# A change to a kernel

A Trainium2 kernel in raw Bass. Each change is traced through the code before it is run; then its result is given, and at the end why.

## The inputs

From the reference program:

~~~python
D_MODEL = 2048
BATCH = 1
SEQ = 256
DEPTH = 1
HEAD_DIM = 128
N_HEADS = D_MODEL // HEAD_DIM
MIX_W = N_HEADS * HEAD_DIM
A_HEADS = 3 * N_HEADS // 8
C_HEADS = N_HEADS // 4
B_HEADS = N_HEADS - A_HEADS - C_HEADS
A_W = A_HEADS * HEAD_DIM
B_W = B_HEADS * HEAD_DIM
C_W = C_HEADS * HEAD_DIM
DIL_PATTERNS = ((128, 1), (512, 4), (2048, 16))
BAND_BLK = 128
NSA_KV = 2
NSA_GROUP = B_HEADS // NSA_KV
KV_W = NSA_KV * HEAD_DIM
CMP_LEN = 32
CMP_STRIDE = 16
SLC_LEN = 64
SLC_TOPN = 8
NSA_WINDOW = 512
FORCE = 1e4
MOBA_BLK = 256
MOBA_TOPK = 3
GATHER_QBLK = 16
REL_BUCKETS = 32
REL_MAX_DIST = 1024
PEER_HEADS = 8
PEER_NKEYS = 128
PEER_EXPERTS = PEER_NKEYS * PEER_NKEYS
PEER_DQ = 256
PEER_TOPK = 16
PEER_TOKBLK = 128
PLE_DIM = 256
EPS = 1e-6
PROJ_SPLITS = (A_W, A_W, A_W, B_W, KV_W, KV_W, KV_W, KV_W, KV_W, KV_W, 3 * B_HEADS, C_W, C_W, C_W)
PROJ_COLS = sum(PROJ_SPLITS)
PROJ_BOUNDS = tuple(int(c) for c in np.cumsum(PROJ_SPLITS)[:-1])
_drawn_inputs = setup_inputs
def setup_inputs(seed: int = 0) -> dict:
    key = jax.random.key(seed)
    k = jax.random.split(key, 20)
    f32 = jnp.float32
    def nrm(kk, shape, scale):
        return jax.random.normal(kk, shape, f32) * scale
    return {
        'x': nrm(k[0], (BATCH, SEQ, D_MODEL), 1.0),
        'p': nrm(k[1], (DEPTH, BATCH, SEQ, PLE_DIM), 1.0),
        'ln_mix': 1.0 + nrm(k[2], (DEPTH, D_MODEL), 0.02),
        'w_in': nrm(k[3], (DEPTH, D_MODEL, PROJ_COLS), D_MODEL ** -0.5),
        'cmp_wk': nrm(k[4], (DEPTH, CMP_LEN, HEAD_DIM, HEAD_DIM), (CMP_LEN * HEAD_DIM) ** -0.5),
        'cmp_wv': nrm(k[5], (DEPTH, CMP_LEN, HEAD_DIM, HEAD_DIM), (CMP_LEN * HEAD_DIM) ** -0.5),
        'cmp_pos': nrm(k[6], (DEPTH, CMP_LEN, HEAD_DIM), 0.1),
        'out_norm': 1.0 + nrm(k[7], (DEPTH, MIX_W), 0.02),
        'w_out': nrm(k[8], (DEPTH, MIX_W, D_MODEL), MIX_W ** -0.5),
        'rel_bias': nrm(k[9], (REL_BUCKETS, N_HEADS), 0.5),
        'ln_ffn': 1.0 + nrm(k[10], (DEPTH, D_MODEL), 0.02),
        'peer_wq': nrm(k[11], (DEPTH, D_MODEL, PEER_HEADS * PEER_DQ), D_MODEL ** -0.5),
        'peer_keys': nrm(k[12], (DEPTH, PEER_HEADS, 2, PEER_NKEYS, PEER_DQ // 2), (PEER_DQ // 2) ** -0.5),
        'peer_u': nrm(k[13], (DEPTH, PEER_EXPERTS, D_MODEL), D_MODEL ** -0.5),
        'peer_v': nrm(k[14], (DEPTH, PEER_EXPERTS, D_MODEL), PEER_HEADS ** -0.5),
        'ln_ple': 1.0 + nrm(k[15], (DEPTH, D_MODEL), 0.02),
        'ple_gate': nrm(k[16], (DEPTH, D_MODEL, D_MODEL), D_MODEL ** -0.5),
        'ple_proj': nrm(k[17], (DEPTH, PLE_DIM, D_MODEL), PLE_DIM ** -0.5),
        'ln_final': 1.0 + nrm(k[18], (D_MODEL,), 0.02),
    }
def setup_inputs(seed=0):
    import zlib
    import numpy as np
    out = dict(_drawn_inputs(seed))
    spreads = {}
    factors = {'out_norm': 2.83, 'ln_ffn': 8.617, 'ln_ple': 64.0, 'ln_final': 8.126}
    for name, (base, spread) in spreads.items():
        noise = np.random.default_rng([zlib.crc32(name.encode()), seed]).standard_normal(out[name].shape)
        drawn = base * np.exp(spread * noise) if base else spread * noise
        out[name] = __import__('jax').numpy.asarray(drawn.astype(out[name].dtype))
    for name, factor in factors.items():
        out[name] = (out[name] * factor).astype(out[name].dtype)
    return out
~~~

## The kernel

This version passes the check below. Parts that the changes do not touch are left out, as marked.

~~~python
import math
import numpy as np
import concourse.bass as bass
from concourse import mybir
SEQ, D, HD = 256, 2048, 128
P = 128
TT = SEQ // P
KT = D // P
A_H, B_H, C_H, KV = 6, 6, 4, 2
NH = A_H + B_H + C_H
GROUP = B_H // KV
GATES = 3 * B_H
CMP_LEN, CMP_STRIDE = 32, 16
NCMP = (SEQ - CMP_LEN) // CMP_STRIDE + 1
# ... lines 15 to 17 left out
BUCKETS, MAX_DIST = 32, 1024
EPS = 1e-6
# ... lines 20 to 22 left out
QA, KA, VA = 0, A_H, 2 * A_H
QB = 3 * A_H
KC, VC = QB + B_H, QB + B_H + KV
KS, VS, KW, VW = VC + KV, VC + 2 * KV, VC + 3 * KV, VC + 4 * KV
QC = VW + KV
KCC, VCC = QC + C_H, QC + 2 * C_H
UNITS = VCC + C_H
GATE_COL = QC * P
V_GROUPS = {u // 2 for u in (*range(VA, VA + A_H), *range(VS, VS + KV), *range(VW, VW + KV), *range(VCC, VCC + C_H))}
IN_ORDER = [KC // 2, VC // 2, *range(QB // 2, KC // 2), KS // 2, VS // 2, KW // 2, VW // 2,
            *[(u + 2 * n) // 2 for n in range(A_H // 2) for u in (QA, KA, VA)],
            QC // 2, KCC // 2, QC // 2 + 1, KCC // 2 + 1, VCC // 2, VCC // 2 + 1]
AT_GROUP = {g: n for n, g in enumerate(IN_ORDER)}
Q_UNIT = [*range(QA, QA + A_H), *range(QB, QB + B_H), *range(QC, QC + C_H)]
SQ_UNIT = [*range(KA, KA + A_H), *range(KS, KS + B_H), *range(KCC, KCC + C_H)]
CHUNK_K, CHUNK_C = 8, 256
XP, XK = 4, 4
WQ_K, WQ_RING = 8, 4
WQ_PER = KT // WQ_K
RING = 4
# ... lines 43 to 51 left out
TOKB = 4
RLEN = 384
# ... lines 54 to 81 left out
class Steps:
    def __init__(self, eng, sem):
        self.eng, self.sem, self.n, self.base = eng, sem, 0, 0
    def did(self, ins):
        ins.then_inc(self.sem, 1)
        self.n += 1
    def wait(self):
        self.eng.wait_ge(self.sem, self.base + self.n)
    def wait_apart(self):
        self.wait()
        self.eng.nop(nofuse=True)
    def enter(self, turn, per_turn):
        self.before, self.per_turn = self.n, per_turn
# ... lines 95 to 98 left out
def build(nc, x, p, ln_mix, w_in, cmp_wk, cmp_wv, cmp_pos, out_norm, w_out, rel_bias, ln_ffn,
# ... lines 100 to 104 left out
    def at(name, offset, shape, dt=fp32):
        return nc.alloc_sbuf_tensor_at(name, shape, dt, offset=base + offset)
    def placer(start):
        cursor = [start]
        def place(name, shape, dt=fp32):
            o = cursor[0]
            cursor[0] += -(-int(np.prod(shape[1:])) * size[dt] // 32) * 32
            return at(name, o, shape, dt)
        return place, cursor
    KB = 1024
# ... lines 115 to 123 stand in the diff
    raw = [at(f"raw{r}", (40 + 8 * r) * KB, [P, CHUNK_K, CHUNK_C]) for r in range(RING)]
    whi = [at(f"whi{b}", (72 + 8 * b) * KB, [P, CHUNK_K, CHUNK_C], f32r) for b in range(2)]
    wlo = [at(f"wlo{b}", (88 + 8 * b) * KB, [P, CHUNK_K, CHUNK_C], f32r) for b in range(2)]
    xthi = at("xthi", 104 * KB, [P, KT, SEQ], f32r)
    xtlo = at("xtlo", 120 * KB, [P, KT, SEQ], f32r)
    pr = at("pr", 136 * KB, [P, UNITS, SEQ])
    o_att = 0
    sc = [at(f"sc{b}", o_att + b * 1536, [P, RLEN]) for b in range(2)]
    pb = [at(f"pb{b}", o_att + 3072 + b * 1536, [P, RLEN]) for b in range(3)]
    gatest = at("gatest", o_att + 3072, [GATES, SEQ])
    pts = [at(f"pts{b}", o_att + 7680 + b * 1536, [P, RLEN]) for b in range(2)]
    wcmp = [at("wk_cmp", 136 * KB, [P, CMP_LEN, HD]), at("wv_cmp", 172 * KB, [P, CMP_LEN, HD])]
    orms = at("orms", 184 * KB, [P, 3, SEQ])
    wqraw = [at(f"wqraw{r}", (40, 48, 56, 152)[r] * KB, [P, WQ_K, CHUNK_C]) for r in range(WQ_RING)]
# ... lines 138 to 173 left out
    tabl = place("tabl", [BUCKETS + 2, NH + RLEN])
# ... lines 175 to 192 left out
    ident = place("ident", [P, P])
    ones = place("ones", [P, P])
    posn = at("posn", 200 * KB + 1024, [CMP_LEN, HD])
    ongn = at("ongn", 200 * KB + 1536, [NH, HD])
    gainn = at("gainn", 200 * KB + 2048, [2 * KT, HD])
# ... lines 198 to 212 left out
    rstd = place("rstd", [P, TT])
# ... lines 214 to 225 left out
    gmix = place("gmix", [P, KT])
# ... lines 227 to 231 left out
    bank = [banks[:, b, :] for b in range(8)]
    X_BANKS = [(4, 8), (0, 4)]
    iotap = bank[2][:, 0:NKEYS]
    v_blocks = [slice(sum(VCOLS[:b]), sum(VCOLS[:b + 1])) for b in range(VBLK)]
    xps = [banks[:, a:b, :].rearrange("p b c -> p (b c)") for a, b in X_BANKS]
    rsmall = nc.dram_tensor("bias_of_heads", (1, NH * RLEN), fp32, kind="Internal").ap()
    rdram = nc.dram_tensor("bias_by_distance", (P, NH * RLEN), fp32, kind="Internal").ap()
    ppdram = nc.dram_tensor("p_projected", (P, TT, D), fp32, kind="Internal").ap()
    def sem(name):
        return nc.alloc_semaphore(name)
# ... lines 242 to 249 stand in the diff
    norms = ["mix", "ffn", "ple", "fin"]
    norm_sq = {n: sem(f"{n}_squared") for n in norms[:3]}
    norm_root = {n: sem(f"{n}_root") for n in norms[:3]}
    norm_done = {n: sem(f"{n}_normed") for n in norms}
    tr_done = {n: sem(f"{n}_transposed") for n in norms[1:3]}
    tr_hi = {n: sem(f"{n}_xthi") for n in norms[:3]}
    tr_lo = {n: sem(f"{n}_xtlo") for n in ("mix", "ple")}
    stages = ["in", "out", "wq", "gate"]
    landed = [sem(f"weights_landed{r}") for r in range(RING)]
    hi_ready = {s: sem(f"{s}_whi") for s in stages if s != "wq"}
    lo_ready = {s: sem(f"{s}_wlo") for s in stages if s != "wq"}
    mm_done = {s: sem(f"{s}_products") for s in stages}
    evac = {s: sem(f"{s}_evacuated") for s in stages}
    NG = {"in": UNITS * P // CHUNK_C, "out": D // CHUNK_C, "wq": D // CHUNK_C, "gate": D // CHUNK_C}
    TURNS_BEFORE = {s: sum(NG[t] // 2 for t in stages[:n]) for n, s in enumerate(stages)}
    small_tr, small_sb = sem("small_transposed"), sem("small_copied")
    r_mm, r_sb, r_out, bias_in = sem("r_mm"), sem("r_sb"), sem("r_out"), sem("bias_in")
    r_small = sem("r_small")
    gate_hi, gate_lo, gate_mm, gate_sig = sem("gate_hi"), sem("gate_lo"), sem("gate_mm"), sem("gate_sig")
    gate_tr, gate_sb, cmp_tr = sem("gates_transposed"), sem("gates_copied"), sem("cmp_values_transposed")
    xcmp_ready, cmp_mm, cmp_sb = sem("xcmp_ready"), sem("cmp_mm"), sem("cmp_sb")
# ... lines 271 to 300 left out
    CALLS = calls()
# ... lines 302 to 306 left out
    GATE_AT, GATE_TR_AT, CMP_AT, CMP_TR_AT = 3, 5, (12, 13, 15, 17), (18, 19)
# ... lines 308 to 329 left out
    WIDE_BANKS = {"out": [(0, 1), (4, 5)], "gate": [(0, 1), (3, 4)]}
    def wide(chunk_tile):
        return chunk_tile[:, :, :].rearrange("p (a b) c -> p a (b c)", b=2)
    def group_sum(stage, g):
        n, h = divmod(g, 2)
        if n < WIDE_TURNS:
            a = WIDE_BANKS[stage][n % 2][0]
            return banks[:, a:a + TT, h * CHUNK_C:(h + 1) * CHUNK_C]
        return bank[WIDE_BANKS[stage][n % 2][h]][:, :].rearrange("p (t c) -> p t c", t=TT)
    def products_for(g):
        return RING * (g // 2 + 1) if g // 2 < WIDE_TURNS else 2 * g + 2
    def weights_of(stage):
        return {"in": w_in, "out": w_out, "gate": ple_gate}[stage]
    block = nc.Block()
# ... lines 344 to 352 stand in the diff
                wide_view = w[0].rearrange("(h k q) c -> q h k c", q=P, k=CHUNK_K // 2)
                def turn(i, peeled, narrow=False):
                    for r in range(RING):
                        if not peeled:
                            sp.wait_ge(lo_ready[stage], i * RING + r - RING + 1)
                        elif after:
                            sp.wait_ge(lo_ready[after], 2 * NG[after] - RING + r + 1)
                        col = (2 * i + r // 2) * CHUNK_C
                        if stage == "gate" and not peeled:
                            sp.nop(nofuse=True)
                        if narrow:
                            sp.dma_start(raw[r][:, :, :], view[:, r % 2, :, bass.ds(col, CHUNK_C)])\
                                .then_inc(landed[r], 16)
                        else:
                            sp.dma_start(wide(raw[r]), wide_view[:, r, :, bass.ds(2 * i * CHUNK_C, 2 * CHUNK_C)])\
                                .then_inc(landed[r], 16)
# ... lines 369 to 375 left out
                for i in range(1, ngroups // 2):
                    turn(i, False, narrow=i >= WIDE_TURNS)
            for n in range(IN_CHUNKS):
                g, half, r = IN_ORDER[n // 2], n % 2, n % RING
                if n >= RING:
# ... lines 381 to 388 stand in the diff
                if n in CMP_LOAD_AT:
                    kv, part = divmod(CMP_LOAD_AT.index(n), 2)
                    ls = slice(part * CMP_LEN // 2, (part + 1) * CMP_LEN // 2)
                    if kv == 1 and part == 0:
                        sp.wait_ge(gate_mm, 1)
# ... lines 394 to 401 left out
            sp.dma_start(gain[:, :], ln_ffn[0:1, :].partition_broadcast(P)).then_inc(gain_in, 16)
# ... lines 403 to 407 left out
            for j in range(WQ_PER * NG["wq"]):
                slot = j % WQ_RING
                if j < WQ_RING:
                    sp.wait_ge(lo_ready["out"], 2 * NG["out"] - RING + j + 1)
                if j >= WQ_RING:
                    sp.wait_ge(mm_done["wq"], j - WQ_RING + 1)
                if j == WQ_RING + 2:
                    sp.wait_ge(norm_done["ffn"], 1 + 4 * TT)
                    pproj_load(1)
                sp.dma_start(wqraw[slot][:, :, :], wq_packed[:, j, :, :]).then_inc(landed[slot], 16)
            sp.wait_ge(norm_done["ffn"], 1 + 4 * TT)
            sp.wait_ge(mm_done["wq"], WQ_PER * NG["wq"])
# ... lines 420 to 440 left out
            sp.dma_start(gain[:, :], ln_final[None, :].partition_broadcast(P)).then_inc(gain_in, 16)
# ... lines 442 to 448 left out
        def _(pool):
            pool.memset(ident[:, :], 0.0).then_inc(pool_step, 1)
            pool.memset(valid[:, :], 1.0).then_inc(pool_step, 1)
            pool.memset(ones[:, :], 1.0).then_inc(const_ready, 1)
            pool.iota(iota[:, :], [[1, NKEYS]], base=0, channel_multiplier=0,
                      allow_small_or_imprecise_dtypes=True).then_inc(const_ready, 1)
            pool.wait_ge(pool_step, 2)
            pool.affine_select(out=ident[:, :], in_=ident[:, :], compare_op=ALU.not_equal, fill=1.0, base=0,
                               pattern=[[-1, P]], channel_multiplier=1).then_inc(const_ready, 1)
            pool.affine_select(out=valid[:, :], in_=valid[:, :], compare_op=ALU.is_ge, fill=0.0,
                               base=-(CMP_LEN - 1), pattern=[[0, 1]], channel_multiplier=1).then_inc(const_ready, 1)
            pool.dma_start(tabl[:, NH:], table[:, NH:]).then_inc(small_in, 16)
            pool.dma_start(tabl[BUCKETS:, 0:NH], table[BUCKETS:, 0:NH]).then_inc(small_in, 16)
            pool.dma_start(tabl[0:BUCKETS, 0:NH], rel_bias).then_inc(small_in, 16)
# ... lines 463 to 561 left out
            pool.wait_ge(mm_done["out"], 2 * NG["out"])
# ... lines 563 to 568 left out
            pool.wait_ge(mm_done["wq"], WQ_PER * NG["wq"])
# ... lines 570 to 596 left out
            def weigh_hots(i, m):
# ... lines 598 to 600 left out
                pool.tensor_tensor(hot2[1][m][:, :, :], hot2[1][m][:, :, :],
                                   tsl[1][:, 2, bass.ds(TOKB * q, TOKB)][:, :, None].broadcast_to([P, TOKB, NKEYS]),
                                   ALU.mult).then_inc(weighted, 1)
# ... lines 604 to 620 left out
            pool.wait_ge(gain_in, 48)
            for g in range(NG["gate"] - 1):
                pool.wait_ge(ple_added, g + 1)
                cols = slice(g * CHUNK_C, (g + 1) * CHUNK_C)
                pool.tensor_tensor(xn[:, :, cols], hres[:, :, cols],
                                   gain[:, None, cols].broadcast_to([P, TT, CHUNK_C]), ALU.mult).then_inc(gained, 1)
# ... lines 627 to 634 stand in the diff
                    act.wait_ge(mm_done[stage], RING * turn + r - 1)
                act.copy(whi[r % 2][:, :, :], raw[r][:, :, :]).then_inc(hi_ready[stage], 1)
            def run(stage, take, presplit=0, beside_first=None, beside=None, after_splits=None):
                def turn(i, peeled, last=False):
                    if not peeled or presplit < 1:
                        split_hi(stage, i, 0, peeled)
                    if not peeled and take:
                        take(2 * i - 1, 1)
                    if not peeled or presplit < 2:
                        split_hi(stage, i, 1, peeled)
# ... lines 645 to 648 left out
                    split_hi(stage, i, 2, peeled)
                    if take:
                        take(2 * i, 0)
                    split_hi(stage, i, 3, peeled)
                turns = NG[stage] // 2
                turn(0, True)
                with act.Fori(1, turns - 1) as i:
                    turn(i, False)
                turn(turns - 1, False, last=True)
                if after_splits:
# ... lines 659 to 690 stand in the diff
                act.wait_ge(s_biased, 2 * c + 2)
                if c >= 3:
                    act.wait_ge(s_pt, c - 2)
                for tt, cols in ((0, slice(0, w0)), (1, slice(w0, w))):
                    act.activation(pb[c % 3][:, cols], sc[c % 2][:, cols], ACT.Exp, bias=negmax[c % 2][:, tt:tt + 1],
                                   accum_out=zsum[c % 2][:, tt:tt + 1]).then_inc(s_prob, 1)
            def copy_pt(c):
# ... lines 698 to 700 left out
                rows_, w = (P, RLEN) if CALLS[c][5] == "full" else (NCMP, SEQ)
                act.copy(pts[c % 2][0:rows_, 0:w], bank[4][0:rows_, 0:w]).then_inc(s_pts, 1)
            def head_out(c):
                h = LAST[c]
                act.wait_ge(s_pv, c + 1)
                act.copy(pr[:, Q_UNIT[h], :], bank[6 + HEAD_ORD[h] % 2][:, 0:SEQ]).then_inc(s_ot, 1)
                if not A_H <= h < A_H + B_H:
                    square(h)
            def square(h):
                act.wait_ge(s_ot, HEAD_ORD[h] + 1)
                act.activation(pr[:, SQ_UNIT[h], :], pr[:, Q_UNIT[h], :], ACT.Square).then_inc(g_sq, 1)
            def group_root(n):
                m = Y_ORDER.index(n)
                act.wait_ge(g_root, m + 1)
                act.activation(orms[:, n, :], orms[:, n, :], ACT.Sqrt).then_inc(g_rstd, 1)
            def y_high(n):
                m = Y_ORDER.index(n)
# ... lines 718 to 735 stand in the diff
                    copy_pt(CALL_AT[j - 1])
                if j == SQUARE_B_AT:
                    for h in range(*GROUPS[2]):
                        square(h)
                if j - 2 in CALL_AT and CALL_AT[j - 2] in LAST:
# ... lines 741 to 744 left out
            act.wait_ge(mm_done["in"], IN_CHUNKS)
            y_high(2)
            split_hi("out", 0, 1, True)
            group_root(1)
            split_hi("out", 0, 2, True)
            y_high(1)
            def rows_hi(g):
                act.wait_ge(tr_done["ffn"], g + 1)
                for u in range(2):
                    k = 2 * g + u
                    act.activation(xf[:, k, :], bank[2 + g % 2][:, u * SEQ:(u + 1) * SEQ], ACT.Copy,
                                   scale=gaint[:, 0, k:k + 1]).then_inc(tr_hi["ffn"], 1)
            def row_squares(g):
                act.wait_ge(evac["out"], g + 1)
                if g >= 4:
                    act.wait_ge(norm_sq["ffn"], TT * (g - 3))
                cols = slice(g * CHUNK_C, (g + 1) * CHUNK_C)
                for tt in range(TT):
                    act.activation(fsq[g % 4][:, tt, :], hres[:, tt, cols], ACT.Square,
                                   accum_out=ssqs[:, tt, g:g + 1]).then_inc(norm_sq["ffn"], 1)
# ... lines 765 to 782 left out
            def take_queries(g):
                act.wait_ge(mm_done["wq"], WQ_PER * (g + 1))
                if g >= 4:
                    act.wait_ge(sc_mm, g - 3)
                act.copy(qt[:, g % 4, :, :], bank[g % 2][:, :].rearrange("p (u t) -> p u t", u=2)).then_inc(evac["wq"], 1)
            def take_scores(g):
                act.wait_ge(sc_mm, g + 1)
                for tt in range(TT):
                    act.activation(scores[:, tt * PEER_H + g, :, :],
                                   bank[2 + g % 2][:, 2 * tt * NKEYS:2 * (tt + 1) * NKEYS].rearrange("p (c k) -> p c k", c=2),
                                   ACT.Copy, scale=rstd[:, tt:tt + 1]).then_inc(sc_sb, 1)
# ... lines 794 to 804 left out
            def copy_x(tt):
                act.copy(xps[tt][:, :], xn[:, tt, :]).then_inc(x_copied, 1)
            def copy_first_x():
                act.wait_ge(kt_sb, 4)
                act.wait_ge(norm_done["ffn"], 1 + 4)
# ... lines 810 to 865 left out
            def tile0_hots(q, m, peeled):
# ... lines 867 to 879 left out
                for a in range(TOKB):
                    act.activation(h[1][:, a, :], h[1][:, a, :], ACT.Copy,
                                   scale=tsl[0][:, 2, bass.ds(TOKB * q + a, 1)]).then_inc(hot_ready, 1)
# ... lines 883 to 912 left out
            def v_halves(i, r, peeled=False):
# ... lines 914 to 923 left out
                act.copy(vhi[r % 2][:, :], vraw[r % VRING][:, :]).then_inc(vhi_ready, 1)
# ... lines 925 to 933 left out
            for n, blk in enumerate(T_BLOCKS):
                for j in range(2):
                    act.wait_ge(tr_done["ple"], 2 * n + j + 1)
                    for u in range(2):
                        k = 4 * blk + 2 * j + u
                        act.activation(xthi[:, k, :], bank[T_BANKS[n % 2][j]][:, u * SEQ:(u + 1) * SEQ], ACT.Copy,
                                       scale=gaint[:, 1, k:k + 1]).then_inc(tr_hi["ple"], 1)
            act.wait_ge(v_used, TT * SLOTS)
            act.wait_ge(sums_added, TT * VBLK)
            for tt in range(TT):
                act.activation(squares[:, tt, :], hres[:, tt, :], ACT.Square, accum_out=ssq[:, tt:tt + 1])\
                    .then_inc(norm_sq["ple"], 1)
            act.wait_ge(norm_root["ple"], 1)
            act.activation(rstd[:, :], ssq[:, :], ACT.Sqrt).then_inc(norm_root["ple"], 1)
            act.wait_ge(norm_done["ple"], 1)
# ... lines 949 to 953 left out
            def sigmoid_out(group, parity):
                act.wait_ge(mm_done["gate"], products_for(group))
# ... lines 956 to 958 left out
                for tt in range(TT):
                    cols = slice(tt * CHUNK_C, (tt + 1) * CHUNK_C)
                    act.activation(sig[parity][:, cols], group_sum("gate", group)[:, tt, :], ACT.Sigmoid, scale=rstd[:, tt:tt + 1])\
                        .then_inc(evac["gate"], 1)
# ... lines 963 to 971 left out
            act.activation(zsum[0][:, 0:1], ones[:, 0:1], ACT.Sqrt)
# ... lines 973 to 975 left out
            act.activation(rstd[:, :], ssq[:, :], ACT.Sqrt).then_inc(fin_root, 1)
            act.wait_ge(norm_done["fin"], 1)
            act.wait_ge(gained, NG["gate"] - 1)
            for tt in range(TT):
                act.mul(xn[:, tt, 0:D // 2], xn[:, tt, 0:D // 2], rstd[:, tt:tt + 1]).then_inc(fin_done[0], 1)
        @block.vector
        def _(dve):
            st = Steps(dve, dve_step)
            def norm_piece(name, b):
# ... lines 985 to 1026 stand in the diff
                dve.tensor_copy(ongt[:, :], bank[6][:, CMP_LEN:CMP_LEN + NH]).then_inc(small_sb, 1)
                dve.tensor_copy(gaint[:, :, :], bank[6][:, CMP_LEN + NH:CMP_LEN + NH + 2 * KT]
                                .rearrange("p (n k) -> p n k", n=2)).then_inc(small_sb, 1)
                dve.wait_ge(r_mm, 1)
                dve.tensor_copy(rvec[:, :], bank[7][0:NH, 0:RLEN]).then_inc(r_sb, 1)
                dve.wait_ge(gate_hi, 1)
                dve.tensor_tensor(wglo[:, :, :], wg[:, :, :], wghi[:, :, :].bitcast(fp32), ALU.subtract)\
                    .then_inc(gate_lo, 1)
            def in_lo(n):
                dve.wait_ge(hi_ready["in"], n + 1)
                dve.tensor_tensor(wlo[n % 2][:, :, :], raw[n % RING][:, :, :], whi[n % 2][:, :, :].bitcast(fp32),
                                  ALU.subtract).then_inc(lo_ready["in"], 1)
            def biased(c):
# ... lines 1040 to 1053 left out
                st.wait()
# ... lines 1055 to 1057 left out
            def normalise(c):
# ... lines 1059 to 1062 left out
                st.wait()
                if gate is not None:
                    st.did(dve.tensor_tensor(r[:, :], r[:, :], gates[:, :, gate], ALU.mult))
                    st.wait()
                if kind == "cmp":
                    st.did(dve.tensor_tensor(r[:, 0:1], r[:, 0:1], valid[:, :], ALU.mult))
                    st.wait()
# ... lines 1070 to 1081 left out
            def scale_heads(n):
                st.wait()
                for h in range(*GROUPS[n]):
                    o = pr[:, Q_UNIT[h], :]
                    dve.scalar_tensor_tensor(out=o, in0=o, scalar=ongt[:, h:h + 1], in1=orms[:, n, :],
                                             op0=ALU.mult, op1=ALU.mult).then_inc(y_ready, 1)
            def y_both(n):
                a, b = GROUPS[n]
                dve.wait_ge(mm_done["in"], IN_CHUNKS)
                dve.wait_ge(y_ready, sum(GROUPS[k][1] - GROUPS[k][0] for k in Y_ORDER[:Y_ORDER.index(n) + 1]))
                st.did(dve.tensor_copy(xthi[:, a:b, :], heads(n, Q_UNIT)))
                st.wait()
                dve.tensor_tensor(xtlo[:, a:b, :], heads(n, Q_UNIT), xthi[:, a:b, :].bitcast(fp32),
                                  ALU.subtract).then_inc(y_lo, 1)
            def y_low(n):
                a, b = GROUPS[n]
                dve.wait_ge(y_hi, (2, 1).index(n) + 1)
                dve.tensor_tensor(xtlo[:, a:b, :], heads(n, Q_UNIT), xthi[:, a:b, :].bitcast(fp32),
                                  ALU.subtract).then_inc(y_lo, 1)
            def out_lo(j):
# ... lines 1102 to 1116 stand in the diff
                    normalise(CALL_AT[j])
                if j == GATE_TR_AT:
                    dve.wait_ge(gate_tr, 1)
                    dve.tensor_copy(gates[:, :, :], bank[7][:, SEQ:SEQ + TT * GATES].rearrange("p (t g) -> p t g", t=TT))\
                        .then_inc(gate_sb, 1)
                    dve.wait_ge(gate_sb, 1)
                if j == CMP_AT[-1]:
                    dve.wait_ge(cmp_mm, 1)
# ... lines 1125 to 1150 left out
            def add_mixer(group, parity):
                dve.wait_ge(mm_done["out"], products_for(group))
# ... lines 1153 to 1155 left out
                dve.tensor_tensor(hres[:, :, cols], hres[:, :, cols],
                                  group_sum("out", group), ALU.add).then_inc(evac["out"], 1)
# ... lines 1158 to 1363 left out
            def add_ple(group, parity):
# ... lines 1365 to 1368 left out
                st.wait()
                dve.tensor_tensor(hres[:, :, cols], hres[:, :, cols], g, ALU.add).then_inc(ple_added, 1)
            def run_gate():
                stage = "gate"
                def split_lo(i, r):
                    dve.wait_ge(hi_ready[stage], RING * i + r + 1)
                    dve.tensor_tensor(wlo[r % 2][:, :, :], raw[r][:, :, :], whi[r % 2][:, :, :].bitcast(fp32),
                                      ALU.subtract).then_inc(lo_ready[stage], 1)
                dve.wait_ge(lo_ready[stage], 1)
# ... lines 1378 to 1392 left out
            st.wait()
            dve.tensor_scalar(ssq[:, :], ssq[:, :], 1.0 / D, EPS, ALU.mult, ALU.add).then_inc(fin_root, 1)
            dve.wait_ge(fin_root, 2)
            dve.reciprocal(rstd[:, :], rstd[:, :]).then_inc(norm_done["fin"], 1)
            dve.wait_ge(norm_done["fin"], 1)
            dve.wait_ge(gained, NG["gate"] - 1)
            for tt in range(TT):
                early, late = slice(D // 2, D - CHUNK_C), slice(D - CHUNK_C, D)
                dve.scalar_tensor_tensor(out=xn[:, tt, late], in0=hres[:, tt, late], scalar=rstd[:, tt:tt + 1],
                                         in1=gain[:, late], op0=ALU.mult, op1=ALU.mult).then_inc(fin_done[1], 1)
# ... lines 1403 to 1405 left out
        def _(pe):
            def wide_chunk(stage, i, r):
                pe.wait_ge(lo_ready[stage], RING * i + r + 1)
                if stage == "gate" and i == 0 and r == RING // 2:
                    pe.wait_ge(tr_lo["ple"], KT)
                if r == 0 and i >= 2:
                    pe.wait_ge(evac[stage], 2 * (i - 1) * (TT if stage == "gate" else 1))
# ... lines 1413 to 1422 left out
                last.then_inc(mm_done[stage], 1)
            def chunk(stage, i, r):
                acc = bank[WIDE_BANKS[stage][i % 2][r // 2]]
                pe.wait_ge(lo_ready[stage], RING * i + r + 1)
                if r == 0:
                    pe.wait_ge(evac[stage], 2 * (i - 1) * (TT if stage == "gate" else 1))
                for k in range(CHUNK_K):
                    kk = r % 2 * CHUNK_K + k
                    for u in range(2):
                        cols = slice(u * P, (u + 1) * P)
                        start = r % 2 == 0 and k == 0 and u == 0
                        stop = r % 2 == 1 and k == CHUNK_K - 1
                        hi, lo = whi[r % 2], wlo[r % 2]
                        dst = acc[:, u * SEQ:(u + 1) * SEQ]
                        parts = [(xthi[:, kk, cols], hi[:, k, :]), (xthi[:, kk, cols], lo[:, k, :]),
                                 (xtlo[:, kk, cols], hi[:, k, :])]
                        for n, (a, b) in enumerate(parts):
# ... lines 1440 to 1465 stand in the diff
                    pe.wait_ge(evac["in"], n - 1)
                for k in range(CHUNK_K):
# ... lines 1468 to 1475 stand in the diff
                            parts = [(xthi[:, kk, cols], hi[:, k, :]), (xthi[:, kk, cols], lo[:, k, :]),
                                     (xtlo[:, kk, cols], hi[:, k, :])]
                        else:
                            parts = [(hi[:, k, cols], xthi[:, kk, :]), (hi[:, k, cols], xtlo[:, kk, :]),
                                     (lo[:, k, cols], xthi[:, kk, :])]
                        for m, (a, b) in enumerate(parts):
                            last = pe.matmul(acc[:, u * SEQ:(u + 1) * SEQ], a, b,
                                             start=half == 0 and k == 0 and u == 0 and m == 0,
                                             stop=half == 1 and k == CHUNK_K - 1 and m == 2, skip_group_check=True)
                last.then_inc(mm_done["in"], 1)
            def gate_products():
# ... lines 1487 to 1492 left out
                last.then_inc(gate_mm, 1)
            def transpose_gates():
                pe.wait_ge(gate_sig, 1)
# ... lines 1496 to 1499 left out
            def compress(part):
# ... lines 1501 to 1509 left out
                if part == CMP_PARTS - 1:
                    last.then_inc(cmp_mm, 1)
# ... lines 1512 to 1522 left out
            def projected(*units):
                pe.wait_ge(evac["in"], max(AT_GROUP[u // 2] for u in units) + 1)
            def add_squares(n, h):
                a, b = GROUPS[n]
                if h > a and (n == 2 or n == 0 and h < a + 4):
                    return
                if n != 1 and h == a:
                    pe.wait_ge(sq_added, Y_ORDER.index(n) + 1)
                else:
                    pe.wait_ge(g_sq, HEAD_ORD[h] + 1)
                if h == a and n != 2:
                    pe.wait_ge(g_root, Y_ORDER.index(n))
                last = pe.matmul(bank[5][:, 0:SEQ], ones[:, :], pr[:, SQ_UNIT[h], :], start=h == a, stop=n == 2 or h == b - 1)
                if n == 2 or h == b - 1:
                    last.then_inc(g_sum, 1)
# ... lines 1538 to 1567 left out
            def values(c):
# ... lines 1569 to 1578 left out
                if kind == "full":
                    pe.matmul(dst[:, 0:SEQ], pr[:, v, 0:P], pt[:, 0:SEQ], start=first, stop=False,
                              skip_group_check=True)
                    last = pe.matmul(dst[:, P:SEQ], pr[:, v, P:SEQ], pt[:, SEQ:RLEN], start=False, stop=final,
                                     skip_group_check=True)
                else:
                    pe.matmul(dst[:, 0:P], vcm[0:NCMP0, v, :], pt[0:NCMP0, 0:P], start=False, stop=False,
                              skip_group_check=True)
                    last = pe.matmul(dst[:, P:SEQ], vcm[0:NCMP, v, :], pt[0:NCMP, P:SEQ], start=False, stop=final,
                                     skip_group_check=True)
                last.then_inc(s_pv, 1)
# ... lines 1590 to 1597 stand in the diff
                    compress(CMP_AT.index(j))
                if j == CMP_TR_AT[0]:
                    transpose_compressed()
                if j == CMP_TR_AT[1]:
                    transpose_compressed_values()
                if j in CALL_AT:
# ... lines 1604 to 1616 left out
            pe.wait_ge(evac["in"], NG["in"])
            pe.wait_ge(y_lo, 1)
            def transpose_rows(g):
                pe.wait_ge(evac["out"], g + 1)
                if g >= 2:
                    pe.wait_ge(tr_hi["ffn"], 2 * (g - 1))
# ... lines 1623 to 1648 left out
            def key_scores(g):
                pe.wait_ge(evac["wq"], g + 1)
# ... lines 1651 to 1660 left out
            for g in range(NG["wq"]):
                acc = bank[g % 2]
                for r in range(WQ_PER):
                    slot = (WQ_PER * g + r) % WQ_RING
                    pe.wait_ge(landed[slot], 16 * (TURNS_BEFORE["wq"] + g // 2 + 1))
                    if g == 0 and r == 0:
                        pe.wait_ge(evac["out"], NG["out"])
                    if g >= 2 and r == 0:
                        pe.wait_ge(evac["wq"], g - 1)
# ... lines 1670 to 1809 left out
~~~

## The check

Each version is built for the chip and then run in the instruction-level simulator with its race detector on. The run must end, and the outputs must be finite and agree with the reference within bounds. A version can fail by a data race, a semaphore race, a deadlock, NaN or inf, wrong values, a read of memory that it has not written, or a refusal by the build. The simulator fills memory that was never written with NaN and refuses most reads of bytes that still belong to an earlier tile. The race detector takes semaphore waits and drains, with what follows from them, as order. Queue order serves between TensorE's matmuls and transposes, except in the row-tile case below; on another engine it does not order a compute instruction's write after an earlier compute instruction's read, whatever the distance. It also counts as data races, when nothing orders them, two engines on one PSUM bank and 32-partition quadrant, reads included; two matmuls from different row tiles of one tiling mode into one bank and quadrant; and two Pool instructions in which different Q7 cores both read or both write the same 16 partitions, the cores being counted from each operand's start partition. A wait on an engine's compute instruction covers its earlier compute instructions. Most reads of SBUF or PSUM bytes last written under another tensor's name are refused, padding included.

## Change 1, to the kernel above

~~~diff
--- before.py
+++ after.py
@@ -115,9 +115,8 @@
     hres = at("hres", 0, [P, TT, D])
     xn = at("xn", 16 * KB, [P, TT, D])
     xraw = at("xraw", 0, [P, KT, SEQ])
-    xnt = at("xnt", 16 * KB, [P, KT, SEQ])
     xsq = at("xsq", 136 * KB, [P, KT, SEQ])
-    rstdb = at("rstdb", 184 * KB, [P, SEQ])
+    rstdb = at("rstdb", 198 * KB + 512, [P, SEQ])
     xpart = at("xpart", 186 * KB, [P, XP, XK // 2, SEQ])
     gain = at("gain", 32 * KB, [P, D])
     bias = at("bias", 16 * KB, [P, NH, RLEN])
@@ -242,8 +241,9 @@
     dve_step, pool_step = sem("dve_step"), sem("pool_step")
     const_ready = sem("const_ready")
     xt_in = [sem(f"x_transposed_in{p}") for p in range(XP)]
-    xt_ss, half_lo = sem("xt_square_sums"), sem("first_half_low")
-    xt_part = sem("xt_square_parts")
+    xt_ss, half_hi, half_lo = sem("xt_square_sums"), sem("first_halves_high"), sem("first_halves_low")
+    half_in = [sem(f"first_half_in{n}") for n in range(2)]
+    xt_part, rstd_tr, gate_scaled = sem("xt_square_parts"), sem("rstd_transposed"), sem("gates_scaled")
     x_in, small_in, keys_in = sem("x_in"), sem("small_in"), sem("keys_in")
     wg_in, wcmp_in, pproj_in = sem("wg_in"), sem("wcmp_in"), sem("pproj_in")
     gain_in = sem("gain_in")
@@ -344,9 +344,13 @@
     with block:
         @block.sync
         def _(sp):
+            sp.dma_start(gmix[:, :], gmix_in).then_inc(gain_in, 16)
             for c in range(XP):
                 sp.dma_start(xraw[:, c * XK:(c + 1) * XK, :], xt[:, c * XK:(c + 1) * XK, :]).then_inc(xt_in[c], 16)
-            sp.dma_start(gmix[:, :], gmix_in).then_inc(gain_in, 16)
+                n, h = divmod(c, 2)
+                col = IN_ORDER[n // 2] * CHUNK_C
+                sp.dma_start(raw[n][:, h * XK:(h + 1) * XK, :], w_in[0, c * XK * P:(c + 1) * XK * P, col:col + CHUNK_C]
+                             .rearrange("(k q) c -> q k c", q=P)).then_inc(landed[n] if h else half_in[n], 16)
             def stream(stage, ngroups, after=None, between=None):
                 w = weights_of(stage)
                 view = w[0].rearrange("(h k q) c -> q h k c", q=P, k=CHUNK_K)
@@ -381,8 +385,9 @@
                     sp.wait_ge(lo_ready["in"], n - RING + 1)
                 col = g * CHUNK_C + (GATES if g >= QC // 2 else 0)
                 rows_ = slice(half * CHUNK_K * P, (half + 1) * CHUNK_K * P)
-                sp.dma_start(raw[r][:, :, :], w_in[0, rows_, col:col + CHUNK_C].rearrange("(k q) c -> q k c", q=P))\
-                    .then_inc(landed[r], 16)
+                if n >= 2:
+                    sp.dma_start(raw[r][:, :, :], w_in[0, rows_, col:col + CHUNK_C].rearrange("(k q) c -> q k c", q=P))\
+                        .then_inc(landed[r], 16)
                 if n == 1:
                     sp.dma_start(wg[:, :, :], w_in[0, :, GATE_COL:GATE_COL + GATES].rearrange("(k q) c -> q k c", q=P))\
                         .then_inc(wg_in, 16)
@@ -627,8 +632,15 @@
         @block.scalar
         def _(act):
             def take_hi(c):
-                act.wait_ge(norm_done["mix"], c + 1)
-                act.copy(xthi[:, c * XK:(c + 1) * XK, :], xnt[:, c * XK:(c + 1) * XK, :]).then_inc(tr_hi["mix"], 1)
+                act.wait_ge(xt_in[c], 16)
+                for k in range(c * XK, (c + 1) * XK):
+                    last = act.activation(xthi[:, k, :], xraw[:, k, :], ACT.Copy, scale=gmix[:, k:k + 1])
+                last.then_inc(tr_hi["mix"], 1)
+            def half_high(c):
+                n, h = divmod(c, 2)
+                act.wait_ge(landed[n] if h else half_in[n], 16)
+                ks = slice(h * XK, (h + 1) * XK)
+                act.copy(whi[n][:, ks, :], raw[n][:, ks, :]).then_inc(hi_ready["in"] if h else half_hi, 1)
             def split_hi(stage, turn, r, peeled):
                 act.wait_ge(landed[r], 16 * (TURNS_BEFORE[stage] + turn + 1))
                 if not (peeled and r < 2):
@@ -659,32 +671,30 @@
                     after_splits()
                 if take:
                     take(2 * turns - 1, 1)
+            act.wait_ge(gain_in, 16)
             for c in range(XP):
-                act.wait_ge(xt_in[c], 16)
-                act.activation(xsq[:, c * XK:(c + 1) * XK, :], xraw[:, c * XK:(c + 1) * XK, :], ACT.Square)\
-                    .then_inc(norm_sq["mix"], 1)
-            act.wait_ge(norm_root["mix"], 1)
-            act.activation(rstdb[:, :], rstdb[:, :], ACT.Sqrt).then_inc(norm_root["mix"], 1)
-            split_hi("in", 0, 0, True)
-            take_hi(0)
-            take_hi(1)
-            split_hi("in", 0, 1, True)
-            take_hi(2)
-            take_hi(3)
+                take_hi(c)
+                half_high(c)
+            def square_x():
+                for c in range(XP):
+                    act.activation(xsq[:, c * XK:(c + 1) * XK, :], xraw[:, c * XK:(c + 1) * XK, :], ACT.Square)\
+                        .then_inc(norm_sq["mix"], 1)
+            def root_x():
+                act.wait_ge(norm_root["mix"], 1)
+                act.activation(rstdb[:, :], rstdb[:, :], ACT.Sqrt).then_inc(norm_root["mix"], 1)
             def gate_weights_hi():
                 act.wait_ge(wg_in, 16)
                 act.copy(wghi[:, :, :], wg[:, :, :]).then_inc(gate_hi, 1)
             def take(n):
                 g, acc = IN_ORDER[n], bank[n % 2]
                 act.wait_ge(mm_done["in"], 2 * n + 2)
-                if n == AT_GROUP[QA // 2]:
-                    act.wait_ge(cmp_mm, 1)
-                if g in V_GROUPS:
-                    act.copy(pr[:, 2 * g:2 * g + 2, :].rearrange("p u (t c) -> p t u c", t=TT),
-                             acc[:, :].rearrange("p (t u c) -> p t u c", t=TT, u=2)).then_inc(evac["in"], 1)
-                else:
-                    act.copy(pr[:, 2 * g:2 * g + 2, :], acc[:, :].rearrange("p (u t) -> p u t", u=2))\
-                        .then_inc(evac["in"], 1)
+                act.wait_ge(evac["in"], n)
+                act.wait_ge(rstd_tr, 2)
+                for t in range(TT):
+                    last = act.activation(pr[:, 2 * g:2 * g + 2, t * P:(t + 1) * P],
+                                          acc[:, t * 2 * P:(t + 1) * 2 * P].rearrange("p (u c) -> p u c", u=2),
+                                          ACT.Copy, scale=rstd[:, t:t + 1])
+                last.then_inc(evac["in"], 1)
             def exps(c):
                 w = RLEN if CALLS[c][5] == "full" else NCMP0 + NCMP
                 w0 = P if CALLS[c][5] == "full" else NCMP0
@@ -718,18 +728,22 @@
                 a, b = GROUPS[n]
                 act.wait_ge(y_ready, sum(GROUPS[k][1] - GROUPS[k][0] for k in Y_ORDER[:m + 1]))
                 act.copy(xthi[:, a:b, :], heads(n, Q_UNIT)).then_inc(y_hi, 1)
-            gate_weights_hi()
             for j in range(IN_CHUNKS + 1):
-                if j % 2:
+                if j % 2 and IN_ORDER[j // 2] in V_GROUPS:
                     take(j // 2)
+                if j == 2:
+                    root_x()
                 if j + 2 < IN_CHUNKS:
                     split_hi("in", (j + 2) // RING, (j + 2) % RING, False)
+                if j == 0:
+                    square_x()
+                    gate_weights_hi()
                 if j + 2 == IN_CHUNKS:
                     act.wait_ge(mm_done["in"], IN_CHUNKS - 1)
                     split_hi("out", 0, 0, True)
                 if j == GATE_AT:
-                    act.wait_ge(gate_mm, 1)
-                    act.activation(gatest[:, :], bank[7][0:GATES, 0:SEQ], ACT.Sigmoid).then_inc(gate_sig, 1)
+                    act.wait_ge(gate_scaled, 1)
+                    act.activation(gatest[:, :], gatest[:, :], ACT.Sigmoid).then_inc(gate_sig, 1)
                 if j in CALL_AT:
                     exps(CALL_AT[j])
                 if j - 1 in CALL_AT:
@@ -985,42 +999,48 @@
                 tt, cols = b // 4, slice(b % 4 * 512, (b % 4 + 1) * 512)
                 dve.scalar_tensor_tensor(out=xn[:, tt, cols], in0=hres[:, tt, cols], scalar=rstd[:, tt:tt + 1],
                                          in1=gain[:, cols], op0=ALU.mult, op1=ALU.mult).then_inc(norm_done[name], 1)
-            def scale_xt(c):
-                for k in range(c * XK, (c + 1) * XK):
-                    last = dve.scalar_tensor_tensor(out=xnt[:, k, :], in0=xraw[:, k, :], scalar=gmix[:, k:k + 1],
-                                                    in1=rstdb[:, :], op0=ALU.mult, op1=ALU.mult)
-                last.then_inc(norm_done["mix"], 1)
             def take_lo(c):
                 dve.wait_ge(tr_hi["mix"], c + 1)
-                ks = slice(c * XK, (c + 1) * XK)
-                dve.tensor_tensor(xtlo[:, ks, :], xnt[:, ks, :], xthi[:, ks, :].bitcast(fp32), ALU.subtract)\
-                    .then_inc(tr_lo["mix"], 1)
-            def chunk_lo(r, ks, done):
-                dve.wait_ge(hi_ready["in"], r + 1)
-                dve.tensor_tensor(wlo[r][:, ks, :], raw[r][:, ks, :], whi[r][:, ks, :].bitcast(fp32), ALU.subtract)\
-                    .then_inc(done, 1)
+                for k in range(c * XK, (c + 1) * XK):
+                    last = dve.scalar_tensor_tensor(out=xtlo[:, k, :], in0=xraw[:, k, :], scalar=gmix[:, k:k + 1],
+                                                    in1=xthi[:, k, :].bitcast(fp32), op0=ALU.mult, op1=ALU.subtract)
+                last.then_inc(tr_lo["mix"], 1)
+            def half_low(c):
+                n, h = divmod(c, 2)
+                dve.wait_ge(hi_ready["in"] if h else half_hi, n + 1)
+                ks = slice(h * XK, (h + 1) * XK)
+                dve.tensor_tensor(wlo[n][:, ks, :], raw[n][:, ks, :], whi[n][:, ks, :].bitcast(fp32), ALU.subtract)\
+                    .then_inc(lo_ready["in"] if h else half_lo, 1)
+            dve.wait_ge(gain_in, 16)
             for c in range(XP):
-                dve.wait_ge(norm_sq["mix"], c + 1)
-                a, b = xsq[:, c * XK:c * XK + XK // 2, :], xsq[:, c * XK + XK // 2:(c + 1) * XK, :]
-                dve.tensor_tensor(xpart[:, c, :, :], a, b, ALU.add).then_inc(xt_part, 1)
-            dve.wait_ge(xt_ss, 1)
-            dve.tensor_scalar(rstdb[:, :], bank[5][:, 0:SEQ], 1.0 / D, EPS, ALU.mult, ALU.add)\
-                .then_inc(norm_root["mix"], 1)
-            dve.wait_ge(norm_root["mix"], 2)
-            st.did(dve.reciprocal(rstdb[:, :], rstdb[:, :]))
-            dve.wait_ge(gain_in, 16)
-            st.wait()
-            scale_xt(0)
-            chunk_lo(0, slice(0, XK), half_lo)
-            take_lo(0)
-            chunk_lo(0, slice(XK, CHUNK_K), lo_ready["in"])
-            scale_xt(1)
-            take_lo(1)
-            scale_xt(2)
-            take_lo(2)
-            chunk_lo(1, slice(0, CHUNK_K), lo_ready["in"])
-            scale_xt(3)
-            take_lo(3)
+                take_lo(c)
+                half_low(c)
+            def add_squares():
+                for c in range(XP):
+                    dve.wait_ge(norm_sq["mix"], c + 1)
+                    a, b = xsq[:, c * XK:c * XK + XK // 2, :], xsq[:, c * XK + XK // 2:(c + 1) * XK, :]
+                    st.did(dve.tensor_tensor(xpart[:, c, :, :], a, b, ALU.add))
+                for n in (2, 1):
+                    st.wait()
+                    st.did(dve.tensor_tensor(xpart[:, 0:n, :, :], xpart[:, 0:n, :, :], xpart[:, n:2 * n, :, :], ALU.add))
+                st.wait()
+                dve.tensor_tensor(xpart[:, 0, 0, :], xpart[:, 0, 0, :], xpart[:, 0, 1, :], ALU.add).then_inc(xt_part, 1)
+            def root_x():
+                dve.wait_ge(xt_ss, 1)
+                dve.tensor_scalar(rstdb[:, :], bank[5][:, 0:SEQ], 1.0 / D, EPS, ALU.mult, ALU.add)\
+                    .then_inc(norm_root["mix"], 1)
+                dve.wait_ge(norm_root["mix"], 2)
+                dve.reciprocal(rstdb[:, :], rstdb[:, :]).then_inc(norm_done["mix"], 1)
+                dve.wait_ge(norm_done["mix"], 1)
+            def take_scaled(n):
+                g, acc = IN_ORDER[n], bank[n % 2]
+                dve.wait_ge(mm_done["in"], 2 * n + 2)
+                if n:
+                    dve.wait_ge(evac["in"], n)
+                if n == AT_GROUP[QA // 2]:
+                    dve.wait_ge(cmp_mm, 1)
+                dve.tensor_tensor(pr[:, 2 * g:2 * g + 2, :], acc[:, :].rearrange("p (u t) -> p u t", u=2),
+                                  rstdb[:, None, :].broadcast_to([P, 2, SEQ]), ALU.mult).then_inc(evac["in"], 1)
             def small_copies():
                 dve.wait_ge(small_tr, 3)
                 dve.tensor_copy(post[:, :], bank[6][:, 0:CMP_LEN]).then_inc(small_sb, 1)
@@ -1102,15 +1122,28 @@
                 dve.wait_ge(hi_ready["out"], j + 1)
                 dve.tensor_tensor(wlo[j % 2][:, :, :], raw[j % RING][:, :, :], whi[j % 2][:, :, :].bitcast(fp32),
                                   ALU.subtract).then_inc(lo_ready["out"], 1)
-            small_copies()
             dve.wait_ge(const_ready, 4)
             for j in range(IN_CHUNKS):
+                if j == 2:
+                    root_x()
+                    take_scaled(0)
+                if j % 2 and j >= 3 and IN_ORDER[j // 2] not in V_GROUPS:
+                    take_scaled(j // 2)
                 if j in CALL_AT:
                     if CALL_AT[j] == 0:
                         dve.wait_ge(bias_in, 32)
                     biased(CALL_AT[j])
                 if j + 2 < IN_CHUNKS:
                     in_lo(j + 2)
+                if j == 0:
+                    small_copies()
+                    add_squares()
+                if j == GATE_AT:
+                    dve.wait_ge(gate_mm, 1)
+                    dve.tensor_tensor(gatest[:, :], bank[7][0:GATES, 0:SEQ], rstdb[0:GATES, :], ALU.mult)\
+                        .then_inc(gate_scaled, 1)
+                    dve.wait_ge(rstd_tr, 1)
+                    dve.tensor_copy(rstd[:, :], bank[5][:, SEQ:SEQ + TT * P:P]).then_inc(rstd_tr, 1)
                 if j + 2 == IN_CHUNKS:
                     out_lo(0)
                 if j in CALL_AT:
@@ -1440,26 +1473,27 @@
                             last = pe.matmul(dst, a, b, start=start and n == 0, stop=stop and n == 2,
                                              skip_group_check=True)
                 last.then_inc(mm_done[stage], 1)
-            pe.wait_ge(const_ready, 4)
-            for c in range(XP):
-                pe.wait_ge(xt_part, c + 1)
-                for h in range(XK // 2):
-                    last = pe.matmul(bank[5][:, 0:SEQ], ones[:, :], xpart[:, c, h, :], start=c == 0 and h == 0,
-                                     stop=c == XP - 1 and h == XK // 2 - 1)
-            last.then_inc(xt_ss, 1)
-            for n in range(8):
-                pe.matmul(bank[4][:, 0:SEQ], ones[:, :], xpart[:, n % XP, n // XP, :], start=True, stop=True)
-            pe.wait_ge(small_in, 112)
-            pe.transpose(bank[6][:, 0:CMP_LEN], posn[:, :], ident[0:CMP_LEN, 0:CMP_LEN]).then_inc(small_tr, 1)
-            pe.transpose(bank[6][:, CMP_LEN:CMP_LEN + NH], ongn[:, :], ident[0:NH, 0:NH]).then_inc(small_tr, 1)
-            pe.transpose(bank[6][:, CMP_LEN + NH:CMP_LEN + NH + 2 * KT], gainn[:, :], ident[0:2 * KT, 0:2 * KT])\
-                .then_inc(small_tr, 1)
-            pe.matmul(bank[7][0:NH, 0:RLEN], tabl[:, 0:NH], tabl[:, NH:], start=True, stop=True).then_inc(r_mm, 1)
+            def sum_squares():
+                pe.wait_ge(xt_part, 1)
+                pe.matmul(bank[5][:, 0:SEQ], ones[:, :], xpart[:, 0, 0, :], start=True, stop=True).then_inc(xt_ss, 1)
+            def turn_rstd():
+                pe.wait_ge(norm_done["mix"], 1)
+                for tt in range(TT):
+                    last = pe.transpose(bank[5][:, SEQ + tt * P:SEQ + (tt + 1) * P], rstdb[:, tt * P:(tt + 1) * P], ident[:, :])
+                last.then_inc(rstd_tr, 1)
+            def small_products():
+                pe.wait_ge(const_ready, 4)
+                pe.wait_ge(small_in, 112)
+                pe.transpose(bank[6][:, 0:CMP_LEN], posn[:, :], ident[0:CMP_LEN, 0:CMP_LEN]).then_inc(small_tr, 1)
+                pe.transpose(bank[6][:, CMP_LEN:CMP_LEN + NH], ongn[:, :], ident[0:NH, 0:NH]).then_inc(small_tr, 1)
+                pe.transpose(bank[6][:, CMP_LEN + NH:CMP_LEN + NH + 2 * KT], gainn[:, :], ident[0:2 * KT, 0:2 * KT])\
+                    .then_inc(small_tr, 1)
+                pe.matmul(bank[7][0:NH, 0:RLEN], tabl[:, 0:NH], tabl[:, NH:], start=True, stop=True).then_inc(r_mm, 1)
             def in_chunk(j):
                 n, half = j // 2, j % 2
                 g, acc, hi, lo = IN_ORDER[n], bank[n % 2], whi[j % 2], wlo[j % 2]
-                if j == 0:
-                    pe.wait_ge(half_lo, 1)
+                if j < 2:
+                    pe.wait_ge(half_lo, j + 1)
                 else:
                     pe.wait_ge(lo_ready["in"], j + 1)
                 if half == 0 and n >= 2:
@@ -1468,8 +1502,10 @@
                     kk = half * CHUNK_K + k
                     if j < 2 and k % XK == 0:
                         pe.wait_ge(tr_lo["mix"], kk // XK + 1)
-                    if j == 0 and k == XK:
-                        pe.wait_ge(lo_ready["in"], 1)
+                    if j < 2 and k == XK:
+                        pe.wait_ge(lo_ready["in"], j + 1)
+                    if j == 2 and k == XK:
+                        sum_squares()
                     for u in range(2):
                         cols = slice(u * P, (u + 1) * P)
                         if g in V_GROUPS:
@@ -1590,8 +1626,11 @@
             for j in range(IN_CHUNKS + 1):
                 if j < IN_CHUNKS:
                     in_chunk(j)
+                if j == 0:
+                    small_products()
                 if j == GATE_AT:
                     gate_products()
+                    turn_rstd()
                 if j == GATE_TR_AT:
                     transpose_gates()
                 if j in CMP_AT:
~~~

### Trace

1. Hunks in order.
 - Placement: `xnt` (16 KB) goes; `rstdb` moves from 184 KB to 198.5 KB, [P, 256] fp32, 1 KiB.
 - Semaphores: `half_hi`, `half_in[0..1]`, `rstd_tr`, `gate_scaled` are added.
 - SP: `gmix` loads first; chunks 0 and 1 load as four half pieces between the `xraw` pieces, and the loop skips n < 2.
 - ACT: `take_hi` scales `xraw` by `gmix` into `xthi`; `half_high` is added; squares move to j=0 and the root to j=2; `take` serves only V groups, scaled by `rstd`.
 - ACT gate: sigmoid runs in place on `gatest`.
 - DVE: `take_lo`, `half_low`, `add_squares`, `root_x`, `take_scaled`, gate scaling, and the `rstd` copy from bank 5.
 - PE: one sum product in bank 5 at j=2, small products after chunk 0, `turn_rstd` at j=3.

2. Half loads. c = 0..3 gives (n,h) = (0,0), (0,1), (1,0), (1,1), with rows c·512 to c·512+511 of `w_in`. Chunk 1 needs rows 1024..2047, and c=2,3 supply them. The column is `IN_ORDER[0]*CHUNK_C` = 12·256, and 12 < `QC // 2` = 18, so no gate offset is due. Does `landed` keep its count? Only h=1 increments `landed[n]`, by 16, and `if n >= 2` drops the old load. The `TURNS_BEFORE` sums therefore hold.

3. First splits. `half_high` waits `half_in[n]` or `landed[n]` at 16, and increments `half_hi` or `hi_ready`. `half_low` waits n+1 on the same pair. PE chunk 0 waits `half_lo` 1 and `tr_lo` 1, then at k=4 `tr_lo` 2 and `lo_ready` 1. Chunk 1 waits `half_lo` 2, `tr_lo` 3, then 4 and `lo_ready` 2. Each operand is covered. The `raw[0]` reload at n=4 waits `lo_ready` 1, which comes after both low halves, and those waited for ACT's reads. It closes.

4. Values of the split. `xthi` is the rounded `xraw*gmix`; `xtlo` is `(xraw*gmix) - xthi` through `op0=ALU.mult, op1=ALU.subtract`. `gmix` is ordered by `wait_ge(gain_in, 16)` on both ACT and DVE; DVE gets `xraw` through `tr_hi`. The row factor rstd depends on the token alone, so it can follow the product.

5. Sum of squares. DVE makes four pair sums into `xpart`, waits on its step semaphore, adds pieces 2:4 to 0:2, waits, adds 1:2 to 0:1, waits, and adds the last pair. All 16 k-planes end in `xpart[:, 0, 0, :]`. The all-ones product sums partitions into every row. The read-after-write waits that the Trainium skill asks for on VectorE are present (VectorE: DVE Perf Modes).

6. Is there a cycle at the start? ACT j=0 splits chunk 2 (needs `mm_done` 1), squares, then sets `gate_hi`. DVE j=0 does `in_lo(2)`, then small copies, which need `small_tr`, `r_mm` and `gate_hi`; PE gives the first two after chunk 0. `add_squares` then gives `xt_part`. PE chunk 1 needs only the early halves. ACT j=1 splits chunk 3 with `mm_done` 2; DVE j=1 follows. PE chunk 2 stops at k=4 for `xt_part`, which DVE gave at j=0. DVE j=2 gets `xt_ss`, ACT j=2 takes the root, DVE inverts, and `take_scaled(0)` waits `mm_done` 2. PE chunk 4 needs `evac` 1. No cycle among the printed waits.

7. j=3. DVE: `take_scaled(1)` needs `mm_done` 4 and `evac` 1; `in_lo(5)` needs ACT's split of chunk 5, which stands before ACT's `gate_scaled` wait. PE runs chunk 3, gate products, and `turn_rstd` after `norm_done` 1. DVE then scales the gates and copies. No cycle.

8. Who evacuates? `IN_ORDER` = 12, 13, 9, 10, 11, 14, 15, 16, 17, 0, 3, 6, 1, 4, 7, 2, 5, 8, 18, 20, 19, 21, 22, 23; `V_GROUPS` = {6, 7, 8, 15, 17, 22, 23}. n=0 is DVE's at j=2, n=1 at j=3. n=6 (group 15) is ACT's at j=13, n=7 DVE's at j=15, n=8 ACT's at j=17. n=23 is ACT's at j=47. None is missed or doubled.

9. Two engines increment `evac["in"]`: can a wait be met by the wrong one? ACT's `wait_ge(evac["in"], n)` and DVE's `if n:` form make the nth increment follow the previous ones. PE's `n - 1` wait keeps its meaning. No semaphore race.

10. Scaled layouts. A V bank has tokens as partitions and the token tile as the outer column block, so `rstd[:, t]` is right, and the slice `t*2P:(t+1)*2P` viewed as (u c) matches the old rearrangement. In the others the tokens are columns, so `rstdb` broadcast over u is right. DVE has one PSUM and one SBUF input, which is legal.

11. `rstd`. Transposes of `rstdb` land at bank 5 columns 256 and 384; the stepped slice takes those two columns, giving token tt·128+p on partition p. `rstd_tr` goes 1 (PE), 2 (DVE); ACT waits 2. `rstd` is next overwritten in the ffn norm: ACT's last read precedes `evac` 24, PE waits `NG["in"]`, and the out products follow.

12. Bank 5. DVE's sum read precedes `norm_done`, which `turn_rstd` waits for. DVE's copy at j=3 precedes `in_lo(6)` at j=4, which PE chunk 6 waits for, so later bank 5 products follow. The dropped bank 4 products fed no reader.

13. `gatest` at 3072 B lies over `xraw`. ACT's last `xraw` reads are covered by `norm_sq` 4; DVE's own are covered by `tr_lo` 4, PE's products and `gate_mm`. Bank 7: DVE's read is followed by `gate_scaled`, sigmoid and `gate_sig` before PE transposes into it. `rvec` is copied out before `gate_lo`; the wait in `gate_products` is left out.

14. `xsq` and `wk_cmp` share 136..152 KB. Does the first load of `wk_cmp` overtake the squares, now read later? SP waits `lo_ready` n-3. DVE's last `xsq` read comes after `in_lo(2)` (value 3) and before `in_lo(3)` (value 4), so n must be at least 7. `CMP_LOAD_AT` is left out, so this stays open; compression starts only at j=12. `wv_cmp` (172..188 KB) meets `xpart` at 186 KB; its wait on `gate_mm` covers PE's chunk 2 read. `pr` groups 0..7 start at n=9, where DVE waits `cmp_mm`; PE signals it at j=17, and ACT's n=11 follows through `evac`.

15. `rstdb` at 198.5..199.5 KB: `posn` starts at 201 KB and `xpart` ends at 194 KB. The other placements are left out. The move off 184 KB takes it clear of `orms` and `wv_cmp`, which its longer life requires. Small copies now precede the `xpart` sums; their places are also left out. Omitted waiters on the old `norm_done["mix"]` count cannot be checked.

16. Forecast: every printed wait, count and layout closes. The riskiest new accesses are the two-engine evacuation, closed by `wait_ge(evac["in"], n)`, and the late `xsq` read against the `wk_cmp` load, which rests on an omitted constant. The version is expected to pass; a data race over reused SBUF is the main remaining possibility.

Verdict before the run: it passes the check (chance of passing: 77 in 100).

### Result

The version passed the check. It also gave the right result on a Trainium2 chip.

## Why change 1 passed

A near version failed with a data race:

~~~text
RaceCondition: Single-core race (core 0)
READ(rstdb_53) without proper synchronization with prior op WRITE(wv_cmp_77) that updates wcmp_in to 64, but this READ only waited on wcmp_in >= 16.
Prior Instruction I-251 :  SP DMACopy out=[dt.float32@wv_cmp_77_set+2048:[[4096, 128], [128, 16], [1, 128]]] in=[dt.float32@cmp_wv_dram_set+262144:[[512, 32], [16384, 16], [1, 512]]] queue=qSPDynamicHW mode=Copy oob_is_err=True cce_op=AluOpType.bypass single_packet=False dst_dge_shape=(262144, 4, 512, 16, 1048576, 32, 0, 1) ant_dge_precooked=False  update:S[wcmp_in]+=16
[cut]
~~~

From that version to this one:

~~~diff
--- before.py
+++ after.py
@@ -117,5 +117,5 @@
     xraw = at("xraw", 0, [P, KT, SEQ])
     xsq = at("xsq", 136 * KB, [P, KT, SEQ])
-    rstdb = at("rstdb", 187 * KB, [P, SEQ])
+    rstdb = at("rstdb", 198 * KB + 512, [P, SEQ])
     xpart = at("xpart", 186 * KB, [P, XP, XK // 2, SEQ])
     gain = at("gain", 32 * KB, [P, D])
~~~

The change makes `rstdb` live much longer. Before, its last read was in `scale_xt(3)`, which the last products of chunk 1 wait for through `tr_lo`. Now `take_scaled` multiplies by it for every non-V group, up to `IN_ORDER` position 21 (group 21, j=43). The place must therefore stay free during the compression weight loads. `wv_cmp` is [P, 32, 128] fp32 at 172 KB, so 172 to 188 KB. The line that keeps it right is `rstdb = at("rstdb", 198 * KB + 512, [P, SEQ])`, 198.5 to 199.5 KB, clear of `wv_cmp`, `xpart` and `orms`.

The near version put `rstdb` at 187 KB, on the last KiB of `wv_cmp`. The message shows that load: `wv_cmp` from element 2048, bytes 180 to 188 KB, taking `wcmp_in` to 64. The `rstdb` read had only waited for 16; it is likely a `take_scaled` read, since the message does not name the reader. SP's `sp.wait_ge(gate_mm, 1)` orders none of the new `rstdb` reads: PE signals it before `turn_rstd`, and chunk 3 needs only low parts that DVE gives at j=1, ahead of `take_scaled(0)` at j=2. The old 184 KB place also lies under `wv_cmp`; what protected it in the passing kernel was the short life plus that `gate_mm` wait. The rule is the checker's: one engine's read and a DMA write from another engine's queue need a semaphore order when they touch the same bytes. It comes from the message.

The trace in hindsight. The forecast was right. Step 15 decided it: moving `rstdb` off 184 KB "takes it clear of `orms` and `wv_cmp`, which its longer life requires", the fault that the near version shows. Step 16 ranks the shared evacuation and the late `xsq` read above this placement; both do close, the first by `wait_ge(evac["in"], n)`.

Steps 13, 14 and 15 left doubts on unprinted lines: the wait in `gate_products`, `CMP_LOAD_AT` against the required n of at least 7, the other placements near 198.5 KB, and other waiters on `norm_done["mix"]`. The pass shows that none of these fails in the simulator.

To carry over. When a change lets a buffer at a hand-set address be read much later, add up in bytes every tensor loaded during its new life, and check that each overlapping load waits for the last read, not just for an early one.
